# A change to a kernel

A Trainium2 kernel in Tile. Each change is traced through the code before it is run; then its result is given, and at the end why.

## The inputs

From the reference program:

~~~python
D_MODEL = 1024
BATCH = 1
SEQ = 128
DEPTH = 1
DEC_BATCH = 1
DEC_SEQ = 1024
PAST_LEN = 128
GRID_W = 64
MIX_WIDTH = D_MODEL
ATT_WIDTH = MIX_WIDTH // 2
SSM_WIDTH = MIX_WIDTH - ATT_WIDTH
HEAD_DIM = 64
N_ATT_HEADS = ATT_WIDTH // (2 * HEAD_DIM)
SSM_GROUP = 16
N_SSM_GROUPS = SSM_WIDTH // SSM_GROUP
SSM_STATE = 64
IN_WIDTH = 3 * ATT_WIDTH + SSM_WIDTH
D_FF = -(-8 * D_MODEL // (3 * 256)) * 256
N_MOD = 6
Q_BLOCK = 128
ROPE_BASE = 10000.0
NORM_EPS = 1e-6
kernel_name = "hybrid_diffattn_s5_prefix_dit_step"
~~~

The reference program's inputs, by name, type and shape:

~~~text
x_prompt: float32 [1, 128, 1024]
x_sample: float32 [1, 1024, 1024]
cache_k: float32 [1, 1, 128, 8, 64]
cache_v: float32 [1, 1, 128, 4, 128]
state_ssm_re: float32 [1, 1, 2, 32, 64]
state_ssm_im: float32 [1, 1, 2, 32, 64]
c: float32 [1, 1024]
c_ctx: float32 [1024]
w_mod: float32 [1, 1024, 6144]
b_mod: float32 [1, 6144]
norm_g: float32 [1, 4, 1024]
w_in: float32 [1, 1024, 2048]
lam_params: float32 [1, 4, 64]
subln_g: float32 [1, 128]
ssm_lambda_re: float32 [1, 2, 32, 64]
ssm_lambda_im: float32 [1, 2, 32, 64]
ssm_log_step: float32 [1, 2, 32]
ssm_b_re: float32 [1, 2, 32, 64, 16]
ssm_b_im: float32 [1, 2, 32, 64, 16]
ssm_c_re: float32 [1, 2, 32, 16, 64]
ssm_c_im: float32 [1, 2, 32, 16, 64]
ssm_d: float32 [1, 2, 512]
w_glu: float32 [1, 512, 512]
b_glu: float32 [1, 512]
w_o: float32 [1, 1024, 1024]
w_ffn_in: float32 [1, 1024, 5632]
w_ffn_out: float32 [1, 2816, 1024]
~~~

## The kernel

This version passes the check below. Parts that the changes do not touch are left out, as marked.

~~~python
import math
from contextlib import ExitStack
import numpy as np
import concourse.bass as bass
import concourse.tile as tile
from concourse import mybir
from concourse.masks import make_identity
from concourse._compat import with_exitstack
F32 = mybir.dt.float32
F32R = mybir.dt.float32r
BF16 = mybir.dt.bfloat16
I32 = mybir.dt.int32
# ... lines 13 to 20 left out
NH = 4
HD = 64
NG = 32
GC = 16
# ... lines 25 to 28 left out
L_CTX = 128
L_LAT = 1024
CH = 8
NCH = L_LAT // CH
NCC = L_CTX // CH
NS = NCH + NCC
# ... lines 35 to 59 left out
):
    nc = tc.nc
    V, A, G, PE, DMA = nc.vector, nc.scalar, nc.gpsimd, nc.tensor, nc.sync
    def pool(name, bufs=1, space=None, side=None):
        es = ExitStack()
        kw = dict(name=name, bufs=bufs, reuse_waits="tile")
        if space is not None:
            kw["space"] = space
        if side is not None:
# ... lines 69 to 91 left out
    kk_s = [dr.tile([P, 15 * GC], F32, name=f"kk_s{i}") for i in range(NQ)]
# ... lines 93 to 103 left out
    A.copy(identr, ident)
# ... lines 105 to 128 left out
    def rsqrt1s(pl, cols):
        ts = []
        for ss, scale, tag in cols:
            v, y, f = [pl.tile([P, 1], F32, tag=tag + n, name=tag + n) for n in "vyf"]
            yi = pl.tile([P, 1], I32, tag=tag + "i", name=tag + "i")
            ts.append([v, y, f, yi, yi.bitcast(F32)])
        for (v, y, f, yi, cur), (ss, scale, tag) in zip(ts, cols):
            if scale is None:
# ... lines 137 to 151 left out
    def exp_exact(pl, out, x, tag):
        sh = list(x.shape)
# ... lines 154 to 212 left out
    A.dma_start(drow[:, :, 0:GC], d_skip[0].rearrange("d (q g c) -> (d q) g c", g=4, c=GC))
# ... lines 214 to 221 left out
    craw = p0d.tile([64, GC, 2, NST], F32, name="craw")
    braw = p0d.tile([64, 2, NST * GC], F32, name="braw")
# ... lines 224 to 233 left out
    def split_win(c0, kp):
# ... lines 235 to 238 left out
        A.copy(wh, raw)
# ... lines 240 to 245 left out
    later = []
# ... lines 247 to 251 left out
    def win_split(n):
        for _ in range(n):
            if wpos["split"] < len(WSEQ):
# ... lines 255 to 258 left out
                later.append(lambda: win_load(max(0, wpos["split"] + 2 - wpos["load"])))
# ... lines 260 to 295 left out
    A.activation(cs, tr, AF.Sin, scale=0.5)
# ... lines 297 to 345 left out
    ones2 = pp.tile([P, 2, NS], F32, name="ones2")
    G.memset(ones2, 1.0)
    for d, cols in enumerate(((0, NCH), (NCH - 1, NS - 1))):
        for c in cols:
            G.memset(ones2[:, d, c:c + 1], 0.0)
    iot = pp.tile([P, NCH], F32, name="iot")
# ... lines 352 to 406 left out
        A.activation(jx, xt[t], AF.Square, accum_out=ss[:, t:t + 1])
# ... lines 408 to 439 left out
    dmat = pb.tile([P, NQ, GC], F32, name="dmat")
    msk = p0s.tile([P, GC], F32, name="msk")
    V.tensor_reduce(msk, ident.rearrange("p (q c) -> p c q", q=4)[:, 0:GC, :], mybir.AxisListType.X, ALU.add)
    G.tensor_tensor(dcol[:, 0:8], dcol[:, 0:8], dcol[:, 8:16], ALU.add)
    G.tensor_tensor(dmat, dcol[:, 0:8][:, :, None].to_broadcast([P, NQ, GC]),
                    msk[:, None, :].to_broadcast([P, NQ, GC]), ALU.mult)
    one = p0s.tile([P, NCH], F32, name="one")
# ... lines 447 to 455 left out
    def h_mm0(k):
# ... lines 457 to 459 left out
        elif k == 5:
            h0p[5] = ps_t("pt")
        elif k != 4:
# ... lines 463 to 469 left out
    A.copy(rows, pmod)
# ... lines 471 to 495 left out
    def h_part(gi, k, eng):
# ... lines 497 to 509 left out
        elif eng == "V":
# ... lines 511 to 522 left out
    prm = pb.tile([P, NQ, 4, 8, GC], F32, name="prm")
# ... lines 524 to 529 left out
    bst = [p0c.tile([P, GC, 64], F32, name=f"bst{i}") for i in range(2)]
    def bc_b(hf_):
        pt = ps_t(f"pb{hf_}")
        for j in range(8):
            c = hf_ * 8 + j
            PE.transpose(pt[:, j * 64:(j + 1) * 64], braw.rearrange("p r b -> p (r b)")[:, c::GC], ident[0:64, 0:64])
# ... lines 536 to 552 left out
    def bc_a(r):
        for d in range(2):
# ... lines 555 to 557 left out
            A.copy(apw[:, r, :, 4 * d:4 * d + 4, :], src)
    mt = [p0c.tile([P, GC, NQ, 4], F32, name=f"mt{i}") for i in range(2)]
    def bc_m(d, E):
        fr = dq(fre)[:, d][:, None].to_broadcast([P, GC, NQ, 4])
        fi = dq(fim)[:, d][:, None].to_broadcast([P, GC, NQ, 4])
# ... lines 563 to 573 left out
    def after(f):
        later.append(lambda: later.append(f))
    def build(pb2, Q, d, st):
        def prod(dst, i1, i2, m0, nm):
            s = slice(4 * d, 4 * d + 4)
            v = [prm[:, Q, i, s, None, :].to_broadcast([P, 4, nm, GC]) for i in (i1, i2)]
            a = [apw[:, r, Q, s, m0:m0 + nm][:, :, :, None].to_broadcast([P, 4, nm, GC]) for r in (0, 1)]
            tmp = pb2.tile([P, 4, 9, GC], F32, tag="btmp", bufs=2, name="btmp")
# ... lines 582 to 584 left out
        sm = pb2.tile([P, 4, 8, GC], F32, tag="sm", bufs=3, name="sm")
        prod(sm, 0, 1, d, 8)
        o = pb2.tile([P, 4, 9, GC], F32, tag="out", bufs=5, name="out")
        prod(o, 2, 3, 0, 9)
        after(lambda: DMA.dma_start(mat_s[Q][:, d, 0:576], o.rearrange("p g m c -> p (g m c)")))
        st[d] = (o, sm)
    def build_pe(pb2, Q, d, st):
        o, sm = st[d]
        pt = ps_t("psm")
        for g4 in range(4):
            PE.transpose(pt[:, g4 * P:(g4 + 1) * P], sm[:, g4].rearrange("p i c -> p (i c)"), ident)
        smt = pb2.tile([P, 512], F32, tag="smt", bufs=1, name="smt")
        A.copy(smt, pt)
        A.dma_start(mat_s[Q][:, d, 576:1088], smt)
# ... lines 599 to 601 left out
        pqf = prm[:, Q].rearrange("p r g c -> p (r g c)")
        for e in range(2):
            for g4 in range(4):
                PE.matmul(pk[32 * g4:32 * g4 + 32, e * P:(e + 1) * P],
                          pqf[:, (e * 4 + g4) * GC:(e * 4 + g4) * GC + 32],
                          st[e][0][:, g4].rearrange("p m c -> p (m c)")[:, e * GC:e * GC + P],
                          start=True, stop=True, tile_position=(0, 32 * g4))
        kk = pb2.tile([P, 16 * GC], F32, tag="kk", bufs=2, name="kk")
        A.copy(kk[:, 0:128], pk[:, P:2 * P])
        A.copy(kk[:, 128:240], pk[:, 16:128])
        A.copy(kk[:, 240:256], pk[:, 0:16])
        def rest():
            V.tensor_add(kk[:, 112:128], kk[:, 112:128], dmat[:, Q, :])
            V.tensor_add(kk[:, 112:128], kk[:, 112:128], kk[:, 240:256])
            after(lambda: DMA.dma_start(kk_s[Q], kk[:, 0:240]))
        later.append(rest)
# ... lines 618 to 625 left out
    u_sb = [su.tile([P, 8, CH, GC], F32, name=f"u_sb{o}") for o in range(4)]
    uc = su.tile([P, 8, CH, GC], F32, name="uc")
# ... lines 628 to 634 left out
            wh, wl = w[0][:, k % 2, :], w[1][:, k % 2, :]
            la, lb = a[k][:, off:off + P], b[k][:, off:off + P]
            PE.matmul(ps, la, wh, start=(k == 0), stop=False)
            PE.matmul(ps, la, wl, start=False, stop=False)
            PE.matmul(ps, lb, wh, start=False, stop=(k == KD - 1))
            yield ps
    def win_evac(c0, t, ps):
        if c0 >= 1536:
            cu = c0 - 1536
            if t < CH:
                for o in range(cu // P, (cu + NW) // P):
                    A.copy(u_sb[o][:, :, CH - 1 - t, :],
                           ps[:, o * P - cu:(o + 1) * P - cu].rearrange("p (g c) -> p g c", c=GC))
            else:
                st = p1c.tile([P, NW], F32, tag="st", bufs=3, name="st")
                A.copy(st, ps)
                A.dma_start(u_c[:, cu:cu + NW], st)
            return
        st = p1c.tile([P, NW], F32, tag="st", bufs=3, name="st")
        sec, cq = c0 // ATT, c0 % ATT
        if sec == 2 or t == CH:
            A.copy(st, ps)
        else:
            t1 = p1c.tile([P, NW], F32, tag="rt", bufs=1, name="rt")
            nh = NW // HD
            p3 = ps.rearrange("p (h e) -> p h e", e=HD)
            V.tensor_mul(t1.rearrange("p (h e) -> p h e", e=HD), p3,
                         rope["rc"][:, t, :][:, None, :].to_broadcast([P, nh, HD]))
            p5 = ps.rearrange("p (h a b e) -> p b h a e", a=2, b=2, e=16)
            s5 = st.rearrange("p (h a b e) -> p b h a e", a=2, b=2, e=16)
            r5 = rope["rs"][:, t, :].rearrange("p (a e) -> p a e", a=2)[:, None].to_broadcast([P, nh, 2, 16])
            V.scalar_tensor_tensor(s5[:, 0], p5[:, 1], -1.0, r5, ALU.mult, ALU.mult)
            V.tensor_mul(s5[:, 1], p5[:, 0], r5)
            V.tensor_add(st, st, t1)
        dst = (q_s, k_s, v_s)[sec][t]
        on_act = sec == 2 or t == CH
        def store():
            q = A if on_act else DMA
            q.dma_start(dst[:, cq:cq + NW], st)
            if t == CH and sec:
                o = (None, new_k, new_v)[sec].rearrange("a b t h e -> (a b t) (h e)")
                q.dma_start(o[:, cq:cq + NW], st)
        if on_act:
            store()
        else:
            later.append(store)
    def ssm_pipe(sp, Q):
        def col(i, u):
            c = (u // 2) * 16 + 2 * Q + u % 2
            return prq[:, i, c:c + 1]
        f0 = sp.tile([P, 4, NCH], F32, tag="f0", bufs=2, name="f0")
        f1 = sp.tile([P, 4, NCH], F32, tag="f1", bufs=2, name="f1")
        f2 = sp.tile([P, 4, NCH], F32, tag="f2", bufs=2, name="f2")
        for u in range(4):
            A.activation(f0[:, u, :], iot, AF.Copy, scale=col(3, u))
        A.activation(f2, f0, AF.Identity, bias=magic)
        yield
        for u in range(4):
            A.activation(f1[:, u, :], iot, AF.Copy, scale=col(4, u))
        V.scalar_tensor_tensor(f0, f2, -MAGIC, f0, ALU.add, ALU.subtract)
        yield
        V.tensor_sub(f0, f0, f1)
        yield
        A.activation(f2, f0, AF.Identity, bias=magic)
        yield
        mat = sp.tile([P, 2, 512], F32, tag="mat", bufs=1, name="mat")
        DMA.dma_start(mat, mat_s[Q][:, :, 576:1088])
        smt = [mat[:, d, :].rearrange("p (g r n) -> p g r n", g=4, r=2) for d in range(2)]
        V.scalar_tensor_tensor(f0, f2, -MAGIC, f0, ALU.add, ALU.subtract)
        o, gi = Q // 2, (Q % 2) * 4
        pu = ps_t("pu")
        for g4 in range(4):
            PE.transpose(pu[:, g4 * P:(g4 + 1) * P], u_sb[o][:, gi + g4].rearrange("p i c -> p (i c)"), ident)
        U = sp.tile([P, 4, NS], F32, tag="U", bufs=3, name="U")
        A.copy(U[:, :, 0:NCH], pu.rearrange("p (g n) -> p g n", g=4))
        yield
        puc = ps_t("puc")
        r0 = 32 * o
        for g4 in range(4):
            PE.transpose(puc[:, g4 * NCC:(g4 + 1) * NCC],
                         uc[r0:r0 + NCC, gi + g4].rearrange("p i c -> p (i c)"), ident[r0:r0 + NCC, r0:r0 + NCC])
        E = sp.tile([P, 2, 4, 160], F32, tag="E", bufs=2, name="E")
        m = slice(16, 16 + NCH)
        A.activation(f1, f0, AF.Abs)
        A.copy(U[:, :, NCH:NS], puc[:, 0:4 * NCC].rearrange("p (g n) -> p g n", g=4))
        A.activation(E[:, 1, :, m], f0, AF.Sin, scale=TWOPI)
        A.activation(E[:, 0, :, m], f1, AF.Sin, scale=-TWOPI, bias=hpi)
        for off in (0, 144):
            A.copy(E[:, :, :, off:off + 16], E[:, :, :, 16:32])
        yield
        Hp = []
        def tab(d, r):
            e = E[:, r, 2 * d:2 * d + 2]
            return e[..., 16:160] if d == 0 else e[..., 0:144][..., ::-1]
        def rotate(x, d, s):
            tA, tB = tmp("tA"), tmp("tB")
            V.tensor_mul(tA, x, tab(d, 0)[:, None].to_broadcast([P, 2, 2, NS]))
            V.tensor_mul(tB[:, s], x[:, 1 - s], tab(d, 1))
            V.scalar_tensor_tensor(tB[:, 1 - s], x[:, s], -1.0, tab(d, 1), ALU.mult, ALU.mult)
            return tA, tB
        def tmp(n):
            return sp.tile([P, 2, 2, NS], F32, tag=n, bufs=2, name=n)
        def rot_in(d):
            pS = ps1.tile([P, 2, 512], F32, tag="sS", bufs=1, name="pS")
            for pr in range(2):
                for ri in range(2):
                    for two in range(2):
                        g4 = 2 * pr + two
                        PE.matmul(pS[64 * two:64 * two + 64, ri, pr * NS:(pr + 1) * NS],
                                  smt[d][:, g4, ri, :], U[:, g4, :], start=True, stop=True,
                                  tile_position=(0, 64 * two))
            pSv = pS[:, :, 0:2 * NS].rearrange("p r (u c) -> p r u c", u=2)
            tA, tB = rotate(pSv, d, 0)
            St = tmp("St")
            G.tensor_tensor(St, tA, tB, ALU.add)
            c0 = 0 if d == 0 else NCH - 1
            G.tensor_tensor(St[:, :, :, c0], St[:, :, :, c0],
                            hin[:, :, d * 16 + 2 * Q:d * 16 + 2 * Q + 2], ALU.add)
            return St
        def rot_out(d, St):
            Ht = sp.tile([P, 2, 2, NS], F32, tag="Ht", bufs=1, name="Ht")
            for ri in range(2):
                f = [a.rearrange("p u c -> p (u c)") for a in (Ht[:, ri], dr0[d][:, :, :], St[:, ri])]
                if d:
                    f = [a[:, ::-1] for a in f]
                V.tensor_tensor_scan(f[0], f[1], f[2], 0.0, ALU.mult, ALU.add)
            tA, tB = rotate(Ht, d, 1)
            H = sp.tile([P, 4, NS + 1], F32, tag="Hp", bufs=3, name="Hp")
            off = 1 - d
            for ri in range(2):
                for two in range(2):
                    s = slice(64 * two, 64 * two + 64)
                    G.tensor_tensor(H[64 * ri:64 * ri + 64, two::2, off:off + NS],
                                    tA[s, ri], tB[s, ri], ALU.add)
            i0 = Q * 8 + d * 4
            if d == 0:
                G.memset(H[:, :, NCH:NCH + 1], 0.0)
                G.tensor_copy(H[:, :, 0], h0s[:, i0:i0 + 4])
                G.tensor_copy(fin[:, i0:i0 + 4], H[:, :, NS])
            else:
                G.memset(H[:, :, NS:NS + 1], 0.0)
                G.tensor_copy(fin[:, i0:i0 + 4], H[:, :, NCH])
                G.tensor_copy(H[:, :, NCH], h0s[:, i0:i0 + 4])
            Hp.append(H)
        St0 = rot_in(0)
        dr0 = [sp.tile([P, 2, NS], F32, tag=f"dr{d}", bufs=1, name=f"dr{d}") for d in range(2)]
        for u in range(4):
            A.activation(dr0[u // 2][:, u % 2, :], ones2[:, u // 2, :], AF.Copy, scale=col(0, u))
        yield
        St1 = rot_in(1)
        rot_out(0, St0)
        yield
        rot_out(1, St1)
        omat = sp.tile([P, 2, 576], F32, tag="omat", bufs=1, name="omat")
        DMA.dma_start(omat, mat_s[Q][:, :, 0:576])
        T = sp.tile([P, 4, P], F32, tag="T", bufs=1, name="T")
        base = kk_s[Q][:]
        for g4 in range(4):
            DMA.dma_start(T[:, g4, :], bass.AP(tensor=base.tensor, offset=base.offset + g4 * 32 * 240,
                                               ap=[[16, 8], [240, 16], [1, P]]))
        out = [omat[:, d].rearrange("p (g n) -> p g n", g=4) for d in range(2)]
        yield
        yield
        yield
        yl = ps_t("yl")
        for g4 in range(4):
            ol = yl[:, g4 * P:(g4 + 1) * P]
            PE.matmul(ol, U[:, g4, 0:NCH], T[:, g4, :], start=True, stop=False)
            PE.matmul(ol, Hp[0][:, g4, 0:NCH], out[0][:, g4, GC:GC + P], start=False, stop=False)
            PE.matmul(ol, Hp[1][:, g4, 1:1 + NCH], out[1][:, g4, 0:P], start=False, stop=True)
        yc = ps_t("yc")
        for i in range(3):
            for g4 in range(4):
                l, r = ((U[:, g4, 112:144], T[:, g4, :]),
                        (Hp[0][:, g4, 112:144], out[0][:, g4, GC:GC + P]),
                        (Hp[1][:, g4, 113:145], out[1][:, g4, 0:P]))[i]
                PE.matmul(yc[32 * g4:32 * g4 + 32, 0:P], l, r, start=(i == 0), stop=(i == 2),
                          tile_position=(0, 32 * g4))
        ysb = u_sb[o].rearrange("p a b c -> p (a b c)").rearrange("p (j g c) -> p j g c", j=CH, c=GC)
        A.copy(ysb[:, :, gi:gi + 4, :].rearrange("p j g c -> p g j c"),
               yl.rearrange("p (g j c) -> p g j c", g=4, j=CH))
        ycs = sp.tile([P, P], F32, tag="ycs", bufs=2, name="ycs")
        A.copy(ycs, yc[:, 0:P])
        yv = y_c.rearrange("(n j) e -> n j e", j=CH)
        for g4 in range(4):
            e0 = (4 * Q + g4) * GC
            A.dma_start(yv[:, :, e0:e0 + GC],
                          ycs[32 * g4 + 16:32 * g4 + 32, :].rearrange("p (j c) -> p j c", c=GC))
        yield
        if Q % 2 == 1:
            pts = []
            for hf_ in range(2):
                pt = ps_t("pz")
                for j in range(4):
                    PE.transpose(pt[:, j * P:(j + 1) * P],
                                 ysb[:, hf_ * 4 + j].rearrange("p g c -> p (g c)"), ident)
                pts.append(pt)
            for hf_ in range(2):
                A.copy(zl_[o][:, hf_ * 512:(hf_ + 1) * 512], pts[hf_])
    def ssm_last(sp):
        yct = sp.tile([P, 512], F32, tag="mat", bufs=1, name="yct")
        DMA.dma_start(yct, y_c)
        f2 = sp.tile([P, 64], F32, tag="ycs", bufs=2, name="f2")
        V.tensor_copy(dg(f2), dq(fin))
        yield
        pt = ps_t("pf")
        PE.transpose(pt[0:64, 0:P], f2, ident)
        f3 = sp.tile([64, P], F32, tag="f3", bufs=1, name="f3")
        V.tensor_copy(f3, pt[0:64, 0:P])
        yield
        for r, dst in enumerate((new_re, new_im)):
            DMA.dma_start(dst[0, 0].rearrange("d g p -> (d g) p"), f3[:, 64 * r:64 * r + 64])
        pt = ps_t("pyc")
        for o in range(4):
            PE.transpose(pt[:, o * P:(o + 1) * P], yct[:, o * P:(o + 1) * P], ident)
        A.activation(zc_, pt, AF.Gelu_apprx_tanh)
        yield
        for o in range(4):
            A.activation(zl_[o], zl_[o], AF.Gelu_apprx_tanh)
            if o % 2:
                yield
    class Pipe:
        def __init__(self, makers, every):
            self.makers, self.every, self.live, self.n = list(makers), every, [], 0
        def step(self):
            if self.makers and self.n % self.every == 0:
                self.live.append(self.makers.pop(0)())
            self.n += 1
            for n, g in enumerate(list(self.live)):
                if n:
                    yield "part"
                if next(g, "end") == "end":
                    self.live.remove(g)
        def done(self):
            return not self.makers and not self.live
    MSEC = (2048, 3072, 4096, 5120)
    mseq = [(s, k) for s in range(4) for k in range(KD)]
    MP0 = 12
    def mod_steps(pl):
        nl = 0
        def fill(n):
            nonlocal nl
            while nl < min(n + 4, len(mseq)) and (nl < MP0 or "late" in pl):
                s, k = mseq[nl]
                if nl < MP0:
                    load_wm(p0, MSEC[s], D, k, 1, f"x{nl % 4}")
                else:
                    load_wm(pl["late"], MSEC[s], D, k, 4)
                nl += 1
        for n, (s, k) in enumerate(mseq):
            if n in (0, MP0):
                fill(n)
                yield
            if k == 0:
                ps = ps1.tile([P, 512], F32, tag="pmod", bufs=1, name="pmod")[:, 0:NW]
            mod_mm(ps, MSEC[s], NW, k)
            fill(n + 1)
            if k == 1:
                br = p0.tile([P, 4, NW], F32, tag="jx", bufs=1, name="br") if s == 0 else \
                    pl["late"].tile([P, 4, NW], F32, tag="br", bufs=1, name="br") if s > 1 else None
                if s in (0, 3):
                    for i, src in enumerate((b_mod[0:1, MSEC[s]:MSEC[s] + D], norm_g[0, 1 + s // 3 * 2:2 + s // 3 * 2, :])):
                        DMA.dma_start(br[:, i, :], bass.AP(tensor=src.tensor, offset=src.offset,
                                                           ap=[[NW, 4], [0, 32], [1, NW]]))
            if k == KD - 1:
                yield
                if br is None:
                    br = pl["late"].tile([P, 4, NW], F32, tag="br", bufs=1, name="br")
                rows = br[:, 2]
                A.copy(rows, ps)
                if s in (0, 3):
                    def gates(s=s, br=br, rows=rows):
                        V.tensor_add(rows, rows, br[:, 0])
                        V.scalar_tensor_tensor(rows, rows, RS, br[:, 1], ALU.mult, ALU.mult)
                        def store():
                            for q in range(4):
                                DMA.dma_start(gate_s[s // 3][:, q * NW:(q + 1) * NW], rows[32 * q:32 * q + 2, :])
                        later.append(store)
                    later.append(gates)
# ... lines 914 to 926 left out
    def kv_steps(ktp):
# ... lines 928 to 934 left out
        seq = [CH, -1] + list(range(CH))
# ... lines 936 to 939 left out
        def split(n):
# ... lines 941 to 944 left out
            A.copy(ks[:, :, 0, :], kin)
# ... lines 946 to 950 left out
        for n, t in enumerate(seq):
            split(n + 1)
            ks = kss.pop(n)
            for h2 in range(2):
# ... lines 955 to 960 left out
                A.copy(dst, pt.rearrange("p (h n) -> p h n", h=4))
# ... lines 962 to 966 left out
    def z_parts(pl, c):
# ... lines 968 to 972 left out
        for o in range(4):
            z = zl_[o][:, c * KC:c * KC + n]
            A.copy(zh[:, o, 0:n], z)
            E.tensor_tensor(zl[:, o, 0:n], z, zh[:, o, 0:n], ALU.subtract)
            yield
        if n < KC:
            z = zc_.rearrange("p (o n) -> p o n", o=4)
            A.copy(zh[:, :, n:], z)
            V.tensor_sub(zl[:, :, n:], z, zh[:, :, n:])
    def glu_mm(pl, c, late=0):
        zh, zl = zsp.pop(c)
        n = min(KC, L_LAT - c * KC)
        for m in range(4):
# ... lines 986 to 997 left out
            later.append(lambda g=g, m=m: DMA.dma_start(z2_s[c][:, m, :], g))
            yield
            if m:
                later.pop(0)()
        later.pop(0)()
    def front_side():
# ... lines 1004 to 1022 left out
            for k in ks:
                h_part(1, k, "V")
                if k < 7:
                    yield 1
            if ks[-1] == 7:
                bc_a(0)
            next(ms_)
            yield 1
            next(ms_)
            yield
        bc_a(1)
        for n in range(3):
            next(ms_)
            yield 1
        yield
        for k in range(KD):
            h_part(2, k, "GAV"[k % 3])
            if k % 4 > 1:
                next(ms_)
            if k < 7:
                yield 1 if k % 4 < 3 else None
        p0c_es.close()
        p0_es.close()
        pb2_es, pb2 = pool("pb2", side="right")
        p1c_es, p1c = pool("p1c", side="left")
        bsteps = build_steps(pb2)
        mpl["late"] = pb2
        next(ms_)
        win_split(2)
        for n, sh in (("rc", rope_cos), ("rs", rope_sin)):
            rope[n] = p1c.tile([P] + list(sh.shape[1:]), F32, name=n)
            DMA.dma_start(rope[n], sh)
        more, lead = True, 2
        while more:
            more = next(bsteps, "end") != "end"
            yield 1
            lead -= 1
            for n in range(2):
                if lead < 0:
                    more |= next(ms_, "end") != "end"
                if n == 0:
                    yield 1
            yield
        while later:
            later.pop(0)()
        pb2_es.close()
        pb_es.close()
        sp_es, sp = pool("sp", side="right")
        uc0 = sp.tile([P, CH, 8, GC], F32, tag="E", bufs=2, name="uc0")
        G.memset(uc0, 0.0)
        ucv = u_c.rearrange("(n j) (o e) -> o n j e", j=CH, o=4)
        for o in range(4):
            DMA.dma_start(uc0[32 * o:32 * o + NCC].rearrange("p j g c -> p j (g c)"), ucv[o])
        for j in range(CH):
            G.tensor_copy(uc[:, :, CH - 1 - j, :], uc0[:, j])
        yield from ssm_side(sp_es, sp)
    def ssm_side(sp_es, sp):
        nonlocal tm_es
        pipe = Pipe([(lambda Q=Q: ssm_pipe(sp, Q)) for Q in range(NQ)], EVERY)
        while not pipe.done():
            yield from pipe.step()
            yield
        yield from ssm_last(sp)
        sp_es.close()
        kv_es, kv = pool("kv", side="right")
        kvd.update(es=kv_es, l=kv.tile([P, 2 * NH, NKEY], F32R, name="kT"),
                   c=kv.tile([P, 2 * NH, P], F32R, name="kTc"))
        tm_es, tm = pool("tm", side="right")
        n, zs = 0, z_parts(tm, 0)
        for w in kv_steps(tm):
            n += 1
            if n > 4:
                next(zs, None)
            yield w
    pend = tm_es = p1b_es = p1c = p1c_es = None
    rope = {}
    side = front_side()
    STEPS = [(c0, t) for c0 in CHUNKS for t in range(NT)]
    EVERY = 3
    for s, (c0, t) in enumerate(STEPS):
# ... lines 1103 to 1109 stand in the diff
            f()
        mm = win_mm(c0, t)
        part = True
        for n in range(KD // 2):
# ... lines 1114 to 1119 stand in the diff
    win_evac(*pend)
    for f in list(later):
        f()
    for _ in side:
        pass
    p1c_es.close()
    p1b_es.close()
    p1_es.close()
    def rsqrt_pool(pl, ss, n, scale, tag, bufs=1, split=False):
        v = pl.tile([P, n], F32, tag=tag + "v", bufs=bufs, name=tag + "v")
        yi = pl.tile([P, n], I32, tag=tag + "i", bufs=bufs, name=tag + "i")
        y = pl.tile([P, n], F32, tag=tag + "y", bufs=bufs, name=tag + "y")
        f = pl.tile([P, n], F32, tag=tag + "f", bufs=bufs, name=tag + "f")
        G.tensor_scalar(v, ss, scale, EPS, ALU.mult, ALU.add)
        def rest():
            V.tensor_single_scalar(yi, v.bitcast(I32), 1, op=ALU.logical_shift_right)
            V.tensor_scalar(yi, yi, -1, 0x5F3759DF, ALU.mult, ALU.add)
            cur = yi.bitcast(F32)
            for _ in range(3):
                G.tensor_tensor(f, cur, cur, ALU.mult)
                G.tensor_tensor(f, f, v, ALU.mult)
                G.tensor_scalar(f, f, -0.5, 1.5, ALU.mult, ALU.add)
                G.tensor_tensor(y, f, cur, ALU.mult)
                cur = y
            return y
        return rest if split else rest()
    order = [CH] + list(range(CH))
    tl_ = {}
    def q_load(t):
        qin = pa.tile([P, 2 * NH, HD], F32, tag="qin", bufs=2, name="qin")
        DMA.dma_start(qin, q_s[t].rearrange("p (h e) -> p h e", e=HD))
        tl_[t] = dict(qin=qin)
    def q_split(t, late=False):
        qin = tl_[t]["qin"]
        qh, ql = [pa.tile([P, 2 * NH, 2, HD], F32R, tag=n, bufs=1, name=n) for n in ("qh", "ql")]
        A.activation(qh[:, :, 0, :], qin, AF.Copy, scale=0.125)
        tl_[t].update(qh=qh, ql=ql, qT=pa.tile([P, 2 * NH, 2, P], F32R, tag="qT", bufs=2, name="qT"),
                      osb=pa.tile([P, NH, P], F32, tag="osb", bufs=2, name="osb"))
        if not late:
            q_low(t)
    def q_low(t):
        d = tl_[t]
        V.scalar_tensor_tensor(d["ql"][:, :, 0, :], d["qin"], 0.125, d["qh"][:, :, 0, :], ALU.mult, ALU.subtract)
        for x in (d["qh"], d["ql"]):
            G.tensor_scalar(x[:, :, 1, :], x[:, :, 0, :], 1.0, 0.0, ALU.mult, ALU.add)
    def q_trans(t, h):
        pt = ps_t("pq").bitcast(F32R)
        for m in range(2):
            for i, s in enumerate((tl_[t]["qh"], tl_[t]["ql"])):
                PE.transpose(pt[:, (2 * m + i) * P:(2 * m + i + 1) * P],
                             s[:, 2 * h + m].rearrange("p a e -> p (a e)"), identr)
        A.copy(tl_[t]["qT"][:, 2 * h:2 * h + 2].rearrange("p h a n -> p (h a n)"), pt)
    units = [(t, h) for t in order for h in range(NH)]
    us = {}
    def dims(t):
        return (NT, 3, KC, kvd["l"]) if t < CH else (1, 1, P, kvd["c"])
    def qk(i, m):
        t, h = units[i]
        nk, nc3, cw, K = dims(t)
        if m == 0:
            us[i] = dict(mx=pa.tile([P, 2], F32, tag="mx", bufs=4, name="mx"),
                         sm=pa.tile([P, 2], F32, tag="sm", bufs=4, name="sm"), p=[], S=[])
        u = us[i]
        if t == CH:
            S = (ps1.tile([P, 2, 512], F32, tag="sS", bufs=1, name="S")[:, 0:1, :] if m else
                 ps1.tile([P, 512], F32, tag="pmod", bufs=1, name="S")[:, None, :])
        else:
            S = psa.tile([P, 3, 512], F32, tag="S", bufs=2, name="S")
        qT = tl_[t]["qT"]
        for c in range(nc3):
            for j in range(2):
                PE.matmul(S[:, c, 0:cw], qT[:, 2 * h + m, j, :], K[:, 2 * h + m, c * cw:(c + 1) * cw],
                          start=(j == 0), stop=(j == 1))
        u["S"].append(S)
        V.tensor_reduce(u["mx"][:, m:m + 1], S[:, 0:nc3, 0:cw], mybir.AxisListType.XY, ALU.max, negate=True)
    def ex_(i, m):
        t, h = units[i]
        nk, nc3, cw, K = dims(t)
        u = us[i]
        p = pa.tile([P, NKEY], F32, tag=f"p{m}", bufs=2 - m, name=f"p{m}")
        A.activation(p[:, 0:nc3 * cw].rearrange("p (c n) -> p c n", n=cw), u["S"][m][:, 0:nc3, 0:cw], AF.Exp,
                     bias=u["mx"][:, m:m + 1], scale=1.0, accum_out=u["sm"][:, m:m + 1])
        u["p"].append(p)
    def comb(i):
        t, h = units[i]
# ... lines 1205 to 1211 left out
    def wtr(i, b0):
# ... lines 1213 to 1222 left out
        A.copy(wT[:, 0:b1 - b0, :].rearrange("p b n -> p (b n)"), pt[:, 0:(b1 - b0) * P])
# ... lines 1224 to 1247 left out
    def o_store(t):
        d = tl_.pop(t)
        pt = ps_t("pot")
        for h in range(NH):
            PE.transpose(pt[:, h * P:(h + 1) * P], d["osb"][:, h, :], ident)
        oT = pa.tile([P, NH, P], F32, tag="oT", bufs=2, name="oT")
        A.activation(oT.rearrange("p h n -> p (h n)"), pt, AF.Identity, scale=gsub)
        DMA.dma_start(o_s[t], oT)
# ... lines 1256 to 1259 left out
    def wo_split(k, hf_):
        sl = slice(hf_ * 512, hf_ * 512 + 512)
        raw = wor[k].rearrange("p k n -> p (k n)")
        A.copy(woh[k][:, sl], raw[:, sl])
# ... lines 1264 to 1272 left out
    def mx_split(t):
# ... lines 1274 to 1276 left out
        A.copy(mh[:, 0:4], mx_[:, 0:4])
# ... lines 1278 to 1306 left out
    DMA.dma_start(vt[:, 0, :], cache_v.rearrange("a b t h e -> (a b t) (h e)"))
    for t in range(CH):
        DMA.dma_start(vt[:, 1 + t, :], v_s[t])
    def ctx(m):
        if 0 <= m - 2 < NH:
            pv(m - 2)
        if 0 <= m - 1 < NH:
            wtr(m - 1, 0)
        if m < NH:
            qk(m, 0)
            qk(m, 1)
            ex_(m, 0)
            ex_(m, 1)
            comb(m)
    gms = glu_mm(gl, 1)
    for n in range(3):
        next(gms)
        if n == 1:
            q_split(CH)
            q_load(order[2])
    for h in range(NH):
        q_trans(CH, h)
    next(gms)
    ctx(0)
    q_split(order[1])
    for _ in gms:
        pass
    gms = glu_mm(gl, 2, 1)
    for n in range(3):
        if n == 2:
            q_trans(order[1], 0)
            q_trans(order[1], 1)
        next(gms)
        ctx(1 + n)
    ps1_es.close()
    psa_es, psa = pool("psa", space=PSUM)
    for h in range(2, NH):
        q_trans(order[1], h)
    N = len(units)
    wn = 0
    for i in range(NH - 2, N):
        j = i + 2
        ti = i // NH
        if NH <= i + 1 < N:
            ex_(i + 1, 1)
        if j < N:
            qk(j, 0)
        if i >= NH:
            wtr(i, 6)
        if i + 1 >= NH and i + 1 < N:
            comb(i + 1)
        if i == NH - 2:
            ctx(4)
            q_split(order[2])
        if j < N:
            ex_(j, 0)
        if i >= 4 and i % NH != 3 and wn < 2 * KD:
            wo_split(wn // 2, wn % 2)
            wn += 1
        if i == N - 6:
            mx_load(order[0])
        if i == N - 3:
            mx_split(order[0])
        if i == N - 2:
            psa_es.close()
            psw_es, psw = pool("psw", space=PSUM)
            first = wo_mm(order[0])
        if i >= N - 2:
            for _ in range(3):
                next(first, None)
        if i >= NH:
            pv(i)
        if j < N:
            t, h = units[j]
            tj = order.index(t)
            if i < NH - 1:
                qk(j, 1)
                next(gms)
                ctx(5)
            if tj + 1 < NT:
                q_trans(order[tj + 1], h)
            if h == NH - 1 and tj + 2 < NT:
                q_split(order[tj + 2], True)
            if i >= NH and i % NH == 3 and ti > 0:
                o_store(order[ti - 1])
            if i >= NH - 1:
                qk(j, 1)
            if h == NH - 1 and tj + 2 < NT:
                q_low(order[tj + 2])
        elif i >= NH and i % NH == 3 and ti > 0:
            o_store(order[ti - 1])
        if NH <= i + 1 < N:
            wtr(i + 1, 0)
            wtr(i + 1, 3)
        if i == NH - 1:
            for _ in gms:
                pass
            o_sq(CH)
            gl_es.close()
            pw1_es.close()
            pp_es.close()
            pu_es.close()
            pw_es, pwo = pool("pwo", side="left")
            woh = [pwo.tile([P, D], F32R, name=f"woh{k}") for k in range(KD)]
            wol = [pwo.tile([P, D], F32R, name=f"wol{k}") for k in range(KD)]
            pmh_es, pmh = pool("pmh", side="left")
            wo_load(0)
            wo_load(1)
        if i >= NH:
            h = i % NH
            if h == NH - 1:
                o_sq(order[ti])
            if ti > 0:
                tp = order[ti - 1]
                if h == 0:
                    o_red(tp)
                if h == 1:
                    o_norm(tp)
            if h == 0 and ti + 2 < NT:
                q_load(order[ti + 2])
    for _ in first:
        pass
    mx_load(order[1])
    mx_split(order[1])
    mx_load(order[2])
    tp = order[-1]
    o_red(tp)
    o_norm(tp)
    second = wo_mm(order[1])
    for _ in range(4):
        next(second)
    o_store(tp)
    for _ in second:
        pass
    mx_split(order[2])
    mx_load(order[3])
    pa_es.close()
    vp_es.close()
    kvd["es"].close()
    rp_es, rp = pool("rp", side="right")
    w0_es, w0 = pool("w0", side="right")
    pm_es, pmx = pool("pmx", side="right")
    slots = {"r": rp}
    def slot(tag, shape=(P, 4, NB), dt=F32R):
        return slots[tag[0]].tile(list(shape), dt, tag=tag, bufs=1, name=tag)
    quart = [{n: slot(f"r{4 * b + i}", dt=F32) for i, n in enumerate(("A11", "A12", "A21", "A22"))} for b in range(2)]
    aop = {}
    def a_split(n, b, src, th, tl, eng=None):
        h, l = slot(th), slot(tl)
        A.copy(h, src)
        (eng or V).tensor_tensor(l, src, h, ALU.subtract)
        aop[n, b] = (h, l)
    SUMS = {"S3": ("A11", "A21", "A11"), "S1": ("A21", "A22", "A21"), "S2": ("A22", "A11", "A22"),
            "S4": ("A12", "A22", "A12")}
    def a_sum(b, which, eng):
        x, y, out = [quart[b][n] for n in SUMS[which]]
        eng.tensor_tensor(out, x, y, ALU.add if which == "S1" else ALU.subtract)
    def s_split(which, b, th, tl, eng=None):
        a_split(which, b, quart[b][SUMS[which][2]], th, tl, eng)
    def gate_rows(pl, i, tags):
        out = []
        for m in range(2):
            g = pl.tile([P, D], F32, tag=tags[m], bufs=1, name=f"gg{i}{m}")
            DMA.dma_start(g, gate_s[i][m:m + 1, :].to_broadcast([P, D]))
            out.append(g)
        return out
    def xr_load(n):
        xr = pmx.tile([P, D], F32, tag="xr", bufs=1, name="xr")
        DMA.dma_start(xr, x_rows(order[n]))
        ts_[order[n]]["xr"] = xr
    def post_a(n, mid=None):
        t = order[n]
        d = ts_[t]
        st = pmx.tile([P, 1], F32, tag="st", bufs=2, name="st")
        d["x1"] = pmx.tile([P, D], F32, tag="x1", bufs=2, name="x1")
        A.activation(d["x1"], d["ps"], AF.Square, accum_out=st)
        r = rsqrt1(pmx, st, 1.0 / D, "ra")
        if mid:
            mid()
        V.scalar_tensor_tensor(d["x1"], d["ps"], r, gg1[0 if t < CH else 1], ALU.mult, ALU.mult)
        V.tensor_add(d["x1"], d["x1"], d["xr"])
    def post_b(n):
        d = ts_[order[n]]
        st = pmx.tile([P, 1], F32, tag="st", bufs=2, name="st")
        d["xn"] = pmx.tile([P, D], F32, tag="xn", bufs=1, name="xn")
        A.activation(d["xn"], d["x1"], AF.Square, accum_out=st)
        DMA.dma_start(x1_s[order[n]], d["x1"])
        r = rsqrt1(pmx, st, 1.0 / D, "ra")
        V.tensor_scalar(d["xn"], d["x1"], r, RS, ALU.mult, ALU.mult)
    def post_c(n):
        d = ts_.pop(order[n])
        mi = 0 if order[n] < CH else 1
        for h in range(2):
            pt = ps_t("pt2")
            for j in range(4):
                k = 4 * h + j
                PE.transpose(pt[:, j * P:(j + 1) * P], d["xn"][:, k * P:(k + 1) * P], ident)
            for j in range(4):
                k = 4 * h + j
                c = n * P
                while c < (n + 1) * P:
# ... lines 1508 to 1527 left out
    def w_split(f, n, src):
# ... lines 1529 to 1531 left out
        A.copy(h, src)
        V.tensor_sub(l, src, h)
        wop[f, n] = (h, l)
    def w_step(f, s):
# ... lines 1536 to 1541 left out
        elif s == 1:
# ... lines 1543 to 1546 left out
        elif s == 2:
            w_split(f, 5, r11)
        elif s == 3:
            e.tensor_tensor(r12, r22, r12, ALU.subtract)
            w_split(f, 7, r12)
        elif s == 4:
            w_split(f, 2, r21)
        elif s == 5:
# ... lines 1555 to 1559 left out
    for n in range(2, NT):
# ... lines 1561 to 1566 left out
        elif n == 3:
# ... lines 1568 to 1599 left out
    wring.append(("wl", 6))
# ... lines 1601 to 1606 left out
    later = []
# ... lines 1608 to 1610 left out
    def g_store(f, b, h, g):
        later.append(lambda: DMA.dma_start(g_s[f][:, (2 * h + b) * NB:(2 * h + b + 1) * NB], g))
    un = {}
    def prod(f, i, b):
# ... lines 1615 to 1622 left out
        if w[1] == 0:
            wring.append(w[0])
# ... lines 1625 to 1628 left out
        if ready("s1", 1):
            A.copy(u["s1"], u[1])
# ... lines 1631 to 1654 left out
    def flush():
        now, later[:] = list(later), []
        for x in now:
# ... lines 1658 to 1737 left out
    TAIL = list(range(HEAD + 2 * NPAIR, NF))
# ... lines 1739 to 1749 left out
    def fo_split(f, n):
        tag, x = fo[f][n]
        h, l = [take((P, D if n == "w" else NTOK), F32R) for _ in range(2)]
        A.copy(h[1], x)
        V.tensor_sub(l[1], x, h[1])
        fo[f][n] = (h, l)
        free.append(tag)
# ... lines 1757 to 1771 left out
    def w2_tasks(p):
# ... lines 1773 to 1779 left out
        def split(n):
            w = W2[p][n] = take((P, 2, 512), F32R)
            A.copy(w[1][:, 0, :], x(n))
# ... lines 1783 to 1818 left out
    def g2_split(s):
# ... lines 1820 to 1825 left out
        A.copy(h[1][:, 0:n], x[:, 0:n])
        V.tensor_sub(l[1][:, 0:n], x[:, 0:n], h[1][:, 0:n])
        free.append(tag)
# ... lines 1829 to 1836 left out
    def unit(s):
# ... lines 1838 to 1849 left out
        for gi, g in enumerate(groups):
# ... lines 1851 to 1862 left out
            if last:
                a = (acc2[q] if q < 8 else acc8)[gi]
                x = ps[:, 0:len(g), :]
                if c == 0 and gi in ((0, 3) if q < 8 else (1,)):
                    A.copy(a, x)
# ... lines 1868 to 1876 left out
    for f in range(2, NF):
        for n, i in enumerate(ORD):
            flush()
            if wsteps:
                w = wsteps.pop(0)
                w_step(*w)
                if w[1] == 6:
                    later.append(lambda f=w[0] + 2: w_load(f))
            if f == NF - 1:
                if n == 1:
                    fo_load(0)
                elif n == 2:
                    w2_load(0)
                elif n == 3:
                    bg.extend([lambda: fo_split(0, "w"), lambda: fo_split(0, "g")] + w2_tasks(0))
                elif n == 5:
# ... lines 1893 to 1920 left out
    for n, i in enumerate((4, 0, 5, 1, 6, 2, 7, 3, 8)):
        ps = pso.tile([P, 2, 512], F32, tag="o", bufs=4, name="fo")
        fo_mm(ps, range(HEAD), i, (0, 1))
        if i < 4:
            A.copy(acc2[i][1][:, 0, :], ps[:, 0, :])
            V.tensor_sub(acc2[i][1][:, 1, :], ps[:, 1, :], acc2[i][2][:, 1, :])
        else:
            A.copy(acc8[0] if i == 8 else acc2[i - 4][2], ps)
# ... lines 1929 to 1944 left out
    tl_f = list(TAIL)
    tk = []
    for s, (c, q, k) in enumerate(units[:-1]):
# ... lines 1948 to 1957 left out
        elif not last:
# ... lines 1959 to 1964 left out
            elif u == 7:
                mid = tk2[:3]
            elif u == 8:
# ... lines 1968 to 1994 left out
    def gate_rows2():
        out = []
        for m in range(2):
            g = take((P, D), F32)[1]
            DMA.dma_start(g, gate_s[1][m:m + 1, :].to_broadcast([P, D]))
            out.append(g)
# ... lines 2001 to 2009 left out
        A.activation(xt[0], acc_of(n), AF.Square, accum_out=s)
# ... lines 2011 to 2018 left out
    def fin_b(ns):
        rs = rsqrt1s(px, [(x1r[n][1], 1.0 / D, f"rc{n % 2}") for n in ns])
        for n, r in zip(ns, rs):
# ... lines 2022 to 2024 left out
            def store(n=n, a=a):
                DMA.dma_start(y_rows(order[seq[n]]), a)
                x1_load(n + 4)
            later.append(store)
    for n in range(NT - 1):
# ... lines 2030 to 2035 left out
        if n in PA:
            t = take((P, D), F32)
            A.copy(t[1], ps.rearrange("p a n -> p (a n)"))
            G.tensor_tensor(acc_of(n), acc_of(n), t[1], ALU.add)
            free.append(t[0])
# ... lines 2041 to 2060 left out
    for hf_ in range(2):
        ps.append(pso.tile([P, 2, 512], F32, tag="o", bufs=4, name="fo"))
# ... lines 2063 to 2070 left out
    A.activation(fb, fb, AF.Copy, scale=rb)
# ... lines 2072 to 2100 left out
def kernel(**inputs):
# ... lines 2102 to 2108 left out
    named += list(zip(("rope_cos", "rope_sin"), _rope_tables()))
    for name, value in named:
        a = np.ascontiguousarray(value)
        arrays[f"in_{name}_dram"] = a
        args.append(nc.dram_tensor(f"in_{name}_dram", a.shape, _mybir.dt.from_np(a.dtype), kind="ExternalInput").ap())
    for i, (shape, dtype) in enumerate(_OUTS):
        dt = _mybir.dt.from_np(np.dtype(dtype))
        args.append(nc.dram_tensor(f"out_{i}_dram", shape, dt, kind="ExternalOutput").ap())
# ... lines 2117 to 2120 left out
~~~

## The check

Each version is built for the chip and then run in the instruction-level simulator with its race detector on. The run must end, and the outputs must be finite and agree with the reference within bounds. A version can fail by a data race, a semaphore race, a deadlock, NaN or inf, wrong values, a read of memory that it has not written, or a refusal by the build. The simulator fills memory that was never written with NaN and refuses most reads of bytes that still belong to an earlier tile. Tile gives a tile its slot at its first write; tiles of one tag take their slots in the order in which the code first writes them, while other ready work may be reordered; a deadlock over slots is found when the kernel is built.

## Change 1, to the kernel above

~~~diff
--- before.py
+++ after.py
@@ -1103,7 +1103,7 @@
         ci = s // NT
         if wpos["split"] < min(len(WSEQ), 4 * (ci + 1) + (t // 2 if ci else max(0, min(4, s - 4)) if s > 6 else 0)):
             win_split(1)
-        if pend is not None:
+        if pend is not None and s < 64:
             win_evac(*pend)
         now, later[:] = list(later), []
         for f in now:
@@ -1114,6 +1114,8 @@
             ps = [next(mm) for _ in range(2)][0]
             if n < 3 and part:
                 part = next(side, None)
+            if n == 0 and s >= 64:
+                win_evac(*pend)
         while part:
             part = next(side, None)
         pend = (c0, t, ps)
~~~

### Trace

1. The diff, hunk by hunk.
- Hunk 1: `if pend is not None:` gains `and s < 64`. From step 64 on, `win_evac(*pend)` no longer runs at the top of the step. It touches the PSUM tile `ps` held in `pend`, tags "st" (bufs=3) and "rt" in `p1c`, `u_sb`, `q_s/k_s/v_s`, `u_c` and the list `later`.
- Hunk 2: for `s >= 64` the same call runs at `n == 0`, after the first two `next(mm)` and one `next(side)`. No new tile, shape or engine.

2. Range of `s`. `order = [CH] + list(range(CH))` gives NT = 9. IN_WIDTH = 2048. `gate_s[..][:, q * NW:(q + 1) * NW]` for q in 0..3 over D = 1024 gives NW = 256, so 8 chunks and 72 steps, if CHUNKS covers every column once; its definition is left out. The change hits s = 64..71: chunk 7, t = 1..8.

3. Is every step still evacuated exactly once? `pend` is assigned only at the end of a step, so at `n == 0` it still holds step s-1.
- s = 63: top call evacuates (chunk 6, t = 8).
- s = 64: top skipped; `n == 0` evacuates (chunk 7, t = 0).
- s = 68: evacuates t = 3.
- s = 71: evacuates t = 6... correction: s = 71 has t = 8 and evacuates step 70, t = 7.
- After the loop `win_evac(*pend)` handles t = 8.
`KD // 2` = 4, so `n == 0` occurs once per step, and the test stands outside `if n < 3 and part`. The count holds.

4. Does the loop's `ps = [next(mm) ...][0]` change what is evacuated? `pend` is a tuple holding the earlier tile object, and `win_evac` reads its own parameter. The rebinding touches only the loop variable.

5. Does the new accumulation overwrite step s-1's result before it is read? The matmul with `start=(k == 0)` of step s is now traced before the evacuation. If `ps` is a fresh tile per step, Tile tracks each tile and holds the slot until its readers finish. If it were one shared tile, the values would be wrong. The allocation stands in lines 628 to 634, left out. The generator yields `ps` and `pend` carries it, which fits a per-step tile.

6. Does a slot cycle form? Step s's first write now precedes the release of step s-1's tile in trace order, so two of these tiles are live, plus any `ps_t` tile that `next(side)` writes. The evacuation needs the matmuls of step s-1, which come earlier on PE, an "st" slot and the `rope` tables. With one slot, matmul s waits for the evacuation, and the evacuation needs nothing from matmul s. A cycle needs a side instruction fixed ahead of the evacuation that waits on that slot or on PE work fixed behind matmul s. The `bufs` of the `ps` tile is left out, so no cycle follows from the printed lines.

7. Stores through `later`. For `sec` 0 or 1 with `t < CH`, `later.append(store)` used to be flushed in the same step by `now, later[:] = list(later), []`. The append now comes after that flush, so the store runs at the top of step s+1.
- Step 64 writes st#1; its store is traced at step 65's top, before st#2 is written at `n == 0`.
- At most two "st" tiles await a store; bufs=3 covers that.
- Step 71's store and the final one are run by `for f in list(later): f()`.
That loop precedes `p1c_es.close()`, so no tile is used after its pool closes.

8. Does a reader of `q_s`, `k_s` or `v_s` get traced before its delayed store? `q_load` and the `vt` loads stand after the loop. `kv_steps` runs inside `side`, after `ssm_last`, and walks `seq = [CH, -1] + list(range(CH))` with its `split` one step ahead. If chunk 7 held K columns, a lag of one step could matter. The chunk order and the load lines are left out. The SSM pipe needs `u_sb` early, so chunk 7 is unlikely to be the u section.

9. Side pacing. The number and places of `next(side)` calls are unchanged. One side part now precedes the evacuation on ACT or DVE. `while later:` in `front_side` drains the list whenever it runs, and a store drained there is still traced after its `st` writes.

10. Weighing. Each step is evacuated once, operands are unchanged, and the delayed stores are flushed before the pools close. The riskiest new access is the late PSUM read of `pend`'s tile, kept apart if `ps` is a fresh tile per step (step 5). A slot deadlock or an early K read remains possible only through unseen lines. The version should pass.

Verdict before the run: it passes the check (chance of passing: 84 in 100).

### Result

The version produced NaN or inf.

~~~text
NonfiniteError: z2_s2_104 has 16384 nan elements, 25%
~~~

## Trying a fix

The message finds 16384 NaN elements, 25%, in `z2_s2_104`, likely `z2_s[2]`. That is 128 x 128, one of four `m` slices, likely in a load of one 128-column block. At `s` = 71 the moved `win_evac(*pend)` handles `t` = 7 after that step's flush, so its `store` stays in `later`. After the loop, `for f in list(later):` runs it from a copy and never removes it. `glu_mm` appends four stores per `c` and pops four from the front. The stale entry shifts each pop by one, so the `m` = 3 store for `c` = 2 never runs. Formerly the last evacuation, `t` = CH, stored directly and left `later` empty. The repair must empty the queue there, before `glu_mm`; this keeps the moved evacuation.

~~~diff
--- before.py
+++ after.py
@@ -1121,6 +1121,6 @@
         pend = (c0, t, ps)
     win_evac(*pend)
-    for f in list(later):
-        f()
+    while later:
+        later.pop(0)()
     for _ in side:
         pass
~~~

The drain runs the store of `t` = 7 once and leaves `later` empty, so the four pops of each `glu_mm` meet its own four stores and all slices of `z2_s[2]` are written. It also removes the repeated store from an "st" tile whose pool has closed. No tile or byte is added. A callback that appends another is now drained too. A race or wrong value hidden behind the NaN remains possible but looks unlikely. Chance of passing: 93 in 100.

The patched version passed the check.

The run confirms that emptying `later` after the loop removes the failure; the patched version was not run on a chip. It cures the fault and gives up nothing: the evacuation stays at `n == 0` for all eight steps, and the t = 7 store runs once. The tries take for granted that chunk 7 is q or k, a guess, as CHUNKS is left out. A `later[:] = []` after the old `for` should also mend it, if no callback run there appends another; it was not run.

## Why change 1 failed

The rule comes from the code: `glu_mm` needs `later` to be empty on entry, because it takes its own stores back from the front of a list it shares with `win_evac`.

Before the change, the t = 7 store was appended at the top of step 71 and cleared in the same step by `now, later[:] = list(later), []`, so the copying loop after the last step had nothing to leave behind.

A chip would be harmed too: the code reads DRAM that no store has written.

The trace in hindsight. Step 7 reached the right entry and closed too early: "Step 71's store and the final one are run by `for f in list(later): f()`." It assumed that running an entry also removes it. No step visited the next user of the list, the `later.pop(0)()` lines in `glu_mm`, where one entry already queued would have upset the count.

The same step holds two more errors. The final evacuation (t = 8) queues nothing, since `on_act` is true and `store()` runs at once. "No tile is used after its pool closes" is unsupported: the stale store reads `st` again when popped, likely after `p1c_es.close()`, though the message does not report that. Step 10's "the delayed stores are flushed" inherits the mistake. Step 3 also miscounts one case, without bearing on the fault: s = 68 has t = 5 and evacuates step 67, t = 4, not t = 3.

To carry over. When a change moves an append to a deferred-work list past the flush that clears it, check on the last trip whether the next flush removes entries or only runs them. Then count appends against pops for every later user that takes from the front of that list.
